# A change to a kernel

A Trainium2 kernel in raw Bass. Each change is traced through the code before it is run; then its result is given, and at the end why.

## The inputs

From the reference program:

~~~python
D_MODEL = 1024
BATCH = 1
SEQ = 256
DEPTH = 2
HEAD_DIM = 64
ROPE_THETA = 10000.0
RMS_EPS = 1e-6
QBLK = 128
NEG_INF = -1e30
GRID_W = 64
NA_HEADS = 8
NA_ROWS = 8
NA_COLS = 16
NA_WIDTH = NA_HEADS * HEAD_DIM
MLA_HEADS = 8
MLA_Q_RANK = 256
MLA_KV_RANK = 128
MLA_NOPE = 64
MLA_ROPE = 32
MLA_V = 64
DIL_PAIRS = ((128, 1), (512, 4), (2048, 16))
DIL_GROUPS = len(DIL_PAIRS)
DIL_HEADS = D_MODEL // HEAD_DIM
D_FF = 4 * D_MODEL
N_EVEN = (DEPTH + 1) // 2
N_ODD = DEPTH // 2
EVEN_IN = 3 * NA_WIDTH + MLA_Q_RANK + MLA_KV_RANK + MLA_ROPE
EVEN_MIX = NA_WIDTH + MLA_HEADS * MLA_V
ODD_IN = DIL_GROUPS * 3 * DIL_HEADS * HEAD_DIM
ODD_MIX = DIL_HEADS * HEAD_DIM
DEPTH_2 = 1
LRU_WIDTH = 512
LRU_HEADS = 8
LRU_HEAD_DIM = LRU_WIDTH // LRU_HEADS
LRU_CONV = 4
LRU_C = 8.0
MOBA_HEADS = 8
MOBA_HEAD_DIM = 64
MOBA_WIDTH = MOBA_HEADS * MOBA_HEAD_DIM
MOBA_BLOCK = 256
MOBA_TOPK = 3
MOBA_Q_CHUNK = 16
MEM_LEN = 256
XATTN_HEADS = 4
XATTN_HEAD_DIM = 128
N_BRANCH = 3
FFN_CONV = 3
def setup_inputs(seed=0):
    out = dict(first_inputs(seed))
    for name, value in second_inputs(seed + 1).items():
        if name != "x":
            out[name + "_2"] = value
    return out
def setup_inputs(seed=0):
    import zlib
    import numpy as np
    out = dict(_drawn_inputs(seed))
    spreads = {}
    factors = {'ev_q_norm': 4.441,
     'ev_kv_norm': 2.824,
     'mix_norm_gain_2': 3.376,
     'lru_b_a_2': 30.812,
     'lru_b_x_2': 8.0,
     'mem_norm_gain_2': 8.0,
     'ffn_norm_gain_2': 4.158,
     'ffn_conv_b_2': 5.937,
     'final_norm_gain_2': 8.071,
     'lru_conv_b_2': 3.485}
    for name, (base, spread) in spreads.items():
        noise = np.random.default_rng([zlib.crc32(name.encode()), seed]).standard_normal(out[name].shape)
        drawn = base * np.exp(spread * noise) if base else spread * noise
        out[name] = __import__('jax').numpy.asarray(drawn.astype(out[name].dtype))
    for name, factor in factors.items():
        out[name] = (out[name] * factor).astype(out[name].dtype)
    return out
~~~

## The kernel

This version passes the check below. Parts that the changes do not touch are left out, as marked.

~~~python
import numpy as np
import concourse.bass as bass
from concourse import mybir
from contextlib import ExitStack
F32 = mybir.dt.float32
F32R = mybir.dt.float32r
ALU = mybir.AluOpType
ACT = mybir.ActivationFunctionType
AX = mybir.AxisListType
P = 128
S = 256
D = 1024
# ... lines 13 to 15 left out
PARTS = 3
VECS = [("mix0", 8), ("mix1", 8), ("mlp0", 8), ("mlp1", 8), ("fin1", 8), ("mixb", 8), ("memg", 8),
        ("ffng", 8), ("qn", 2), ("kvn", 1), ("cw", 16), ("cb", 4), ("ba", 4), ("bx", 4),
        ("lam", 4)]
FVECS = [("fcw", 72), ("fcb", 24)]
def columns(vecs):
    at, out = 0, {}
# ... lines 23 to 70 left out
    def tell(self, sem, *events, by=1):
        n = self.count[sem.name] = self.count.get(sem.name, 0) + by
        for event in events:
            if self.rehearsing:
                assert event not in self.value, event
                self.value[event] = sem, n
            assert self.value[event] == (sem, n), event
        return sem, by
    def at(self, event):
        return self.value.get(event, (None, 0)) if self.rehearsing else self.value[event]
# ... lines 81 to 85 left out
        self.engine, self.seen = engine, {}
    def wait_ge(self, sem, value):
        if sem is not None and self.seen.get(sem.name, 0) < value:
            self.seen[sem.name] = value
            self.engine.wait_ge(sem, value)
BLEND = ([("gate", j) for j in range(8)] + [("branch", 0), ("gate", 8), ("branch", 1), ("gate", 9), ("branch", 2), ("gate", 10),
                                            ("gate", 11), ("branch", 3), ("branch", 4), ("branch", 5)])
def weight_plan(A):
    plan = []
    def add(name, w, k0, kc, c0, cols, split=True):
        plan.append((name, w[k0:k0 + kc * P, c0:c0 + cols].rearrange("(c p) n -> p c n", p=P), kc, cols, split))
# ... lines 97 to 109 left out
        for half in range(2):
# ... lines 111 to 150 left out
    for half in range(2):
# ... lines 152 to 154 left out
NA, MLA, DIL, MOBA, XA_ = "na", "mla", "dil", "moba", "xa"
# ... lines 156 to 200 left out
UQ, UKV = 8, 9
# ... lines 202 to 205 left out
def build(nc, A, out):
    with ExitStack() as ctx:
        def sb(name, shape, dtype=F32):
            return ctx.enter_context(nc.sbuf_tensor(name, shape, dtype))
        def sem(name):
            return ctx.enter_context(nc.semaphore(name))
        vat, nvec = columns(VECS)
        fat, nfvec = columns(FVECS)
        raw, wlo = [], []
# ... lines 215 to 218 left out
        whi = [sb(f"whi{i}", [P, 2048], F32R) for i in range(PARTS)]
        XT = sb("XT", [P, 8, S])
        XH, XL = sb("XH", [P, 8, S], F32R), sb("XL", [P, 8, S], F32R)
# ... lines 222 to 232 left out
        TA = [sb(f"TA{i}", [P, 512]) for i in range(2)]
        TB = [sb(f"TB{i}", [P, 512]) for i in range(2)]
        SQ = sb("SQ", [P, 3, 512])
        rows_ = TA[0][:, 0:384].rearrange("p (k n) -> p k n", k=3)
# ... lines 237 to 239 left out
        ident = sb("ident", [P, P])
        namask = sb("namask", [P, 64])
        V = sb("V", [P, nvec])
        FV = sb("FV", [P, nfvec])
# ... lines 244 to 246 left out
        s_product, s_score, s_turn, s_value = sem("s_product"), sem("s_score"), sem("s_turn"), sem("s_value")
        s_whi, s_xhi, s_act_out, s_exp, s_square, s_root, s_act = (sem(n) for n in (
            "s_whi", "s_xhi", "s_act_out", "s_exp", "s_square", "s_root", "s_act"))
        s_wlo, s_xlo, s_dve_out, s_max, s_soft, s_sum, s_dve = (sem(n) for n in (
# ... lines 251 to 260 stand in the diff
        assert len(plan) == SLABS
        bank_of, released = {}, {UQ: ["qpw"], UKV: [("product", "vm", 1)]}
        def f32(ap):
            return ap.bitcast(F32)
        def pair(ap):
            return ap.rearrange("p (m t) -> p m t", m=2)
        def twice(r):
            return r.unsqueeze(1).broadcast_to([P, 2, S])
# ... lines 269 to 277 left out
        def gain(name, c):
            return V[:, vat[name] + c:vat[name] + c + 1]
        def fcol(name, c):
            return FV[:, fat[name] + c:fat[name] + c + 1]
        def raw_of(n):
            _, _, kc, cols, _ = plan[n]
            return raw[n % RAW][:, 0:kc * cols].rearrange("p (c n) -> p c n", c=kc)
        def whi_of(n):
            _, _, kc, cols, _ = plan[n]
            return whi[split_at(n) % PARTS][:, 0:kc * cols].rearrange("p (c n) -> p c n", c=kc)
# ... lines 288 to 304 left out
        def acc(slot):
            return SQ[:, slot, :]
        xrow = big(0, 2048, 2)
# ... lines 308 to 315 left out
        QA, KA, VA = big(0, 1024, 4), big(1024, 1024, 4), big(2048, 1024, 2)
        CQ, CK, KR, QR = big(3072, 512, 2), big(3584, 256, 1), big(3840, 256), big(4096, 512, 2)
# ... lines 318 to 328 left out
        QKV = [[big(4608 * par + 512 * n, 512) for n in range(9)] for par in range(3)]
# ... lines 330 to 333 left out
        QB, KB, VB = big(2048, 1024, 4), big(3072, 1024, 4), big(4096, 1024, 2)
        QX, GT = big(5120, 1024, 4), big(6144, 6144, 24)
        XC, AR, UI, UM = (big(12288 + 1024 * n, 1024, 4) for n in range(4))
# ... lines 337 to 341 left out
        MG = big(14336, 2048, 8)
# ... lines 343 to 354 left out
        def o_ready(first):
            def last(c):
                return {EVEN: c, ODD: 8 + 2 * c + 1, LAST: 24 + c}[first]
            return [(OH[:, c, :], OL[:, c, :], ("ohi", last(c)), ("olo", last(c))) for c in range(8)]
        def y_ready():
            return [(YH[:, c, :], YL[:, c, :], "yhi", "ylo") for c in range(4)]
        def g_ready():
            return [(GH[:, c, :], GL[:, c, :], ("ghi", c // 2), ("glo", c // 2)) for c in range(8)]
# ... lines 363 to 369 stand in the diff
        def tensor(pe):
            once = Once(pe)
            used, turn_no = [None] * 8, [0]
            def bank(use):
                i = turn_no[0] % 8
                turn_no[0] += 1
                if used[i] is not None:
                    once.wait_ge(*at(("taken", *used[i])))
                used[i] = use
                bank_of[use] = i
                return ps[i]
            def product(to, l, r, event=None, first=True, last=True, late=False):
# ... lines 382 to 388 stand in the diff
                    m = pe.matmul(to, l[c][a], r[c][b], start=first and k == 0, stop=last and k == 3 * n - 1)
                if event is not None:
                    m.then_inc(*tell(s_product, event))
            def features(n, x, late=False, between=None):
                b = bank(("slab", n))
                for m in range(2):
                    if m and between is not None:
# ... lines 396 to 411 stand in the diff
                for p in range(4):
                    for a, z in ((0, 0), (1, 0), (0, 1)):
                        for c in (2 * p, 2 * p + 1):
                            for n in ns:
# ... lines 416 to 419 left out
                                    i = pe.matmul(b[n][:, m * S:m * S + S], h[a], x[c][z], start=m == c == a == z == 0,
                                                  stop=m == 1 and c == 7 and z == 1)
                                if c == 7 and z == 1:
# ... lines 423 to 433 stand in the diff
                b = bank(("root", name))
                once.wait_ge(*at("ones"))
                once.wait_ge(*at(("norm", name)))
# ... lines 437 to 443 left out
                m.then_inc(*tell(s_product, ("product", "root", name)))
            def turn_in(use, src, loaded, c2):
                b = bank(use)
                once.wait_ge(*at("ident"))
                once.wait_ge(*at(loaded))
                for c in range(2):
                    for t in range(2):
                        cc = 2 * c2 + c
                        m = pe.transpose(b[:, c * S + t * P:c * S + t * P + P], src[t][:, cc * P:(cc + 1) * P], ident[:, :])
                m.then_inc(*tell(s_product, ("product", *use)))
            def score_parts(u):
# ... lines 455 to 459 left out
                if kind == MLA:
                    r0, found = 32 * (n % 4), []
# ... lines 462 to 576 left out
            def keep_busy(n):
                once.wait_ge(*at("ones"))
                for _ in range(n):
                    pe.matmul(ps[7][:, 0:P], ones[:, :], ones[:, :], start=True, stop=True)
            keep_busy(5)
            for c2 in range(2):
                turn_in(("x", c2), [xrow[:, t, :] for t in range(2)], ("x", 0), c2)
# ... lines 584 to 602 stand in the diff
                released[4] = [("product", "slab", 4), ("kw", 1)]
                sums("nq", 1, n=2)
            def rotary_key():
                b = bank(("kr",))
# ... lines 607 to 610 left out
            def latent_queries():
                for j in range(2):
# ... lines 613 to 620 left out
                    mm.then_inc(*tell(s_product, ("product", "qn", j)))
                for j in range(2):
# ... lines 623 to 628 left out
                    mm.then_inc(*tell(s_product, ("product", "qr", j)))
            def latent_keys():
                for j in range(2):
# ... lines 632 to 638 left out
                    mm.then_inc(*tell(s_product, ("product", "kn", j)))
                for t in range(2):
                    b = bank(("vm", t))
                    once.wait_ge(*at(("raw", UKV)))
                    pe.matmul(b[:, :], CK[:, 0, t * P:(t + 1) * P], ukvv[:, :, 64:128], start=True, stop=True).then_inc(
                        *tell(s_product, ("product", "vm", t)))
            def memory(j):
                if j == 0:
                    sums("mem", 1, cols=True)
                (features if j < 2 else tokens)(MEM[j], mem_ready())
            def both_halves(n, x, k):
                project(n, x, k, 0)
                project(n, x, k, 1)
            o = o_ready(EVEN)
# ... lines 653 to 671 stand in the diff
                    k = (9, 11, 16, 18).index(s)
                    both_halves(EVO[k], o, k)
                if s in (10, 13, 15, 17):
                    memory((10, 13, 15, 17).index(s))
# ... lines 676 to 704 left out
            def lru_gate(n):
                for j in range(2):
# ... lines 707 to 714 left out
                    mm.then_inc(*tell(s_product, ("product", "lru", n, j)))
# ... lines 716 to 785 left out
        def scalar(act):
            once = Once(act)
            temp = [None]
            def high(n):
                if not split(n):
                    return
                before = split_at(n) - PARTS
                if before >= 0:
                    for event in released.get(before if before < 8 else before + 2, ()):
                        once.wait_ge(*at(event))
                once.wait_ge(*at(("raw", n)))
                act.activation(whi_of(n), raw_of(n), ACT.Copy, scale=1.0).then_inc(*tell(s_whi, ("whi", n)))
            def ahead(n):
                for k in ahead_of(n):
                    high(k)
            def square(norm, slot, i, x, ready, *more, scale=None, after=None):
                to = acc(slot) if i == 0 else acc(2)
                to = to[:, 0:x.shape[1] * S].rearrange("p (m t) -> p m t", t=S)
                if i and temp[0] is not None:
                    once.wait_ge(*at(temp[0]))
                if after is not None:
                    once.wait_ge(*at(after))
                once.wait_ge(*at(ready))
                if scale is None:
                    m = act.activation(to, x, ACT.Square)
                else:
                    for c in range(x.shape[1]):
                        m = act.activation(to[:, c, :], x[:, c, :], ACT.Square, scale=scale[c])
                m.then_inc(*tell(s_square, ("squared", norm, i), *more))
                if i:
                    temp[0] = ("summed", norm, i)
            def root(norm, slot, cols=False):
# ... lines 818 to 820 left out
            def gained(stage, c, g, *ready):
                for event in ready:
                    once.wait_ge(*at(event))
                act.activation(XH[:, c, :], XT[:, c, :], ACT.Copy, scale=g).then_inc(*tell(s_xhi, ("xhi", stage, c)))
            def gained_dilated(stage, c, g, *ready):
# ... lines 826 to 830 left out
                m.then_inc(*tell(s_xhi, ("xhi", stage, c)))
            def take(use, ready=()):
                once.wait_ge(*at(("product", *use)))
                for event in ready:
                    once.wait_ge(*at(event))
                return ps[bank_of.get(use, 0)]
            def tokens_out(n, dst, scale, *ready):
                b = take(("slab", n), ready)
                for t in range(2):
                    m = act.activation(dst(t), b[:, t * S:t * S + S], ACT.Copy, scale=scale[:, t:t + 1])
                m.then_inc(*tell(s_act_out, ("taken", "slab", n)))
            def exponentials(u):
# ... lines 843 to 847 left out
                for k, (lo, hi) in enumerate(parts_of(u)):
                    m = act.activation(SN[:, u % 3, lo:hi], src[:, lo:hi], ACT.Exp, bias=stat[:, u % 3, k:k + 1],
                                       scale=-1.0 if biased else 1.0, accum_out=stat[:, u % 3, 2 + k:3 + k])
                m.then_inc(*tell(s_exp, ("exp", u), *(() if biased else [("taken", "score", u)])))
            def probs(u):
# ... lines 853 to 856 left out
                act.activation(PT[:, u % 3, 0:w], ps[bank_of.get(("turn", u), 0)][:, 0:w], ACT.Copy, scale=1.0).then_inc(
                    *tell(s_act_out, ("probs", u), ("taken", "turn", u)))
            def outputs(g):
# ... lines 860 to 864 left out
                act.activation(h, v, ACT.Copy, scale=1.0).then_inc(*tell(s_xhi, ("ohi", g)))
# ... lines 866 to 872 left out
            def mlp(layer, norm, slot, follow):
                for j in range(16):
# ... lines 875 to 886 left out
                    act.activation(HH[:, 512 * j:512 * j + 512], TB[j % 2][:, :], ACT.Copy, scale=1.0).then_inc(
                        *tell(s_xhi, ("hhi", layer, j)))
                    if layer == 1 and j == 0:
                        once.wait_ge(*at("lam min"))
                        act.activation(L[1], L[0], ACT.Exp).then_inc(*tell(s_act, "lam exp"))
                for j in range(4):
# ... lines 893 to 923 stand in the diff
                    act.activation(MH[:, c, :], v[:, c % 2, :], ACT.Copy, scale=gain("memg", c)).then_inc(*tell(s_xhi, ("mhi", c)))
                square("mem", 1, c2, v, ("product", "mem", c2), after="ck")
# ... lines 926 to 942 stand in the diff
                        b = take(("qn", j))
                        act.activation(QN[:, 2 * j:2 * j + 2, :], pair(b[:, :]), ACT.Copy, scale=96.0 ** -0.5).then_inc(
                            *tell(s_act_out, ("taken", "qn", j)))
                if s == 5:
                    ahead(9)
                    for j in range(2):
                        b = take(("kn", j))
                        act.activation(KN[:, 2 * j:2 * j + 2, :], pair(b[:, :]), ACT.Copy, scale=1.0).then_inc(
                            *tell(s_act_out, ("taken", "kn", j)))
                    for t in range(2):
                        b = take(("vm", t))
# ... lines 954 to 959 stand in the diff
                    j = (10, 13, 15, 17).index(s)
                    if j == 0:
                        root("mem", 1, cols=True)
                    ahead(MEM[j])
                    if j >= 2:
                        tokens_out(MEM[j], lambda t: MV[:, t, 256 * (j - 2):256 * (j - 2) + 256], RS[:, 1, S:S + 2], ("root", "mem"))
# ... lines 966 to 976 left out
            act.dma_start(dmask, A["c_dmask"]).then_inc(*tell(s_dmask, by=16))
            act.dma_start(ropef, A["c_ropef"]).then_inc(*tell(s_dmask, "dmask", by=16))
            swaps = [0]
            def odd_slab(hb, i):
                n, (g, w) = SLAB_ODD + 9 * hb + i, ORDER[i]
                ahead(n)
                dst = QKV[hb % 3][3 * g + w]
                if w == 2:
# ... lines 985 to 987 left out
                    m.then_inc(*tell(s_act_out, ("taken", "slab", n), ("odd", hb, g, w)))
# ... lines 989 to 993 left out
                act.activation(TA[k][:, :], b[:, :], ACT.Copy, scale=1.0).then_inc(*tell(s_act_out, ("copied", n)))
# ... lines 995 to 1024 left out
            def lru_gate(n):
                dst, bl = ((AR, "ba"), (UI, "bx"))[n]
# ... lines 1027 to 1061 left out
            def branch(i):
                n, half = i // 2, i % 2
# ... lines 1064 to 1150 left out
        def vector(dve):
            once = Once(dve)
            def low(n):
                if not split(n) or pooled(n):
                    return
                once.wait_ge(*at(("raw", n)))
                once.wait_ge(*at(("whi", n)))
                dve.tensor_tensor(wlo_of(n), raw_of(n), f32(whi_of(n)), ALU.subtract).then_inc(*tell(s_wlo, ("wlo", n)))
            def ahead(n):
                for k in ahead_of(n):
                    low(k)
            def add_square(norm, slot, i, done=False, w=512):
                once.wait_ge(*at(("squared", norm, i)))
                if i > 1:
                    once.wait_ge(*at(("summed", norm, i - 1)))
                dve.tensor_tensor(acc(slot)[:, 0:w], acc(slot)[:, 0:w], acc(2)[:, 0:w], ALU.add).then_inc(
                    *tell(s_sum, ("summed", norm, i),))
                if done:
                    a = acc(slot)
                    once.wait_ge(*at(("summed", norm, i)))
                    dve.tensor_tensor(a[:, 0:S], a[:, 0:S], a[:, S:2 * S], ALU.add).then_inc(*tell(s_sum, ("norm", norm)))
            def take(use, ready=()):
                once.wait_ge(*at(("product", *use)))
                for event in ready:
                    once.wait_ge(*at(event))
                return ps[bank_of.get(use, 0)]
# ... lines 1177 to 1186 left out
            def gained(stage, c, g):
                once.wait_ge(*at(("xhi", stage, c)))
                dve.scalar_tensor_tensor(out=XL[:, c, :], in0=XT[:, c, :], scalar=g, in1=f32(XH[:, c, :]), op0=ALU.mult,
                                         op1=ALU.subtract).then_inc(*tell(s_xlo, ("xlo", stage, c)))
# ... lines 1191 to 1208 left out
            def maxima(u):
# ... lines 1210 to 1215 left out
                if kind in (NA, DIL, MOBA):
                    bias = biased(u)
                    for k, (lo, hi) in enumerate(parts_of(u)):
                        m = dve.tensor_tensor_reduce(out=SN[:, u % 3, lo:hi], in0=b[:, lo:hi], in1=bias(lo),
                                                     scale=-0.125 if kind == DIL else -1.0, scalar=3e38, op0=ALU.add, op1=ALU.min,
# ... lines 1221 to 1241 left out
            def outputs(g):
# ... lines 1243 to 1248 left out
                dve.tensor_tensor(l, v, f32(h), ALU.subtract).then_inc(*tell(s_xlo, ("olo", g), ("taken", "value", g)))
# ... lines 1250 to 1263 left out
            def onto(n, j, block):
                b = take(("onto", n, j))
                o = XT[:, 2 * block:2 * block + 2, :]
                dve.tensor_tensor(o, o, pair(b[:, :]), ALU.add).then_inc(*tell(s_dve_out, ("taken", "onto", n, j)))
                once.wait_ge(*at(("taken", "onto", n, j)))
            def onto_natural(n, j):
# ... lines 1270 to 1273 left out
                m.then_inc(*tell(s_dve_out, ("taken", "onto", n, j)))
                once.wait_ge(*at(("taken", "onto", n, j)))
            def down(name, n0, ns, factor, j):
                for s in range(ns):
                    ahead(n0 + ns * j + s)
                for m in range(2):
                    o, t = XT[:, 2 * j + m, :], TA[m][:, 0:S]
                    b = take(("down", name, j, m))
                    dve.tensor_tensor(t, b[:, 0:S], factor, ALU.mult).then_inc(*tell(s_dve_out, ("taken", "down", name, j, m)))
                    once.wait_ge(*at(("taken", "down", name, j, m)))
                    dve.tensor_tensor(o, o, t, ALU.add).then_inc(*tell(s_dve, *([("xt", "down", name, j)] if m else [])))
                once.wait_ge(*at(("xt", "down", name, j)))
            def mlp(layer, norm, slot, follow, beside):
                r = RS[:, slot, 0:S]
                for j in range(16):
# ... lines 1289 to 1296 left out
                    if j == 8:
                        dve.tensor_tensor(r, r, r, ALU.mult).then_inc(*tell(s_dve, ("square root", norm)))
# ... lines 1299 to 1305 left out
                    dve.tensor_tensor(HL[:, 512 * j:512 * j + 512], z, f32(HH[:, 512 * j:512 * j + 512]), ALU.subtract).then_inc(
                        *tell(s_xlo, ("hlo", layer, j)))
                    beside(j)
                once.wait_ge(*at(("square root", norm)))
                for j in range(4):
                    down(layer, W2[layer], 4, r, j)
                    follow(j)
            dve.memset(ones[:, :], 1.0).then_inc(*tell(s_dve, "ones"))
            b = take(("mixgain",))
            dve.tensor_copy(V[:, 0:16], b[:, 0:16]).then_inc(*tell(s_dve_out, ("taken", "mixgain")))
            def first_low(half):
                c = slice(4 * half, 4 * half + 4)
# ... lines 1318 to 1346 stand in the diff
                for m in range(2):
                    i = dve.scalar_tensor_tensor(out=QA[:, 2 * j + m, :].rearrange("p (r c) -> p r c", c=64),
                                                 in0=turned(b[:, m * S:m * S + S]), scalar=0.125, in1=turned(r0),
                                                 op0=ALU.mult, op1=ALU.mult)
                i.then_inc(*tell(s_dve_out, ("taken", "slab", 5 * j)))
            def first_keys(j):
                b = take(("slab", 5 * j + 1))
                dve.tensor_tensor(KA[:, 2 * j:2 * j + 2, :], pair(b[:, :]), twice(r0), ALU.mult).then_inc(
                    *tell(s_dve_out, ("taken", "slab", 5 * j + 1)))
            low(2)
            mean("n0", 0, 8, cols=True)
# ... lines 1358 to 1371 stand in the diff
                inverse("nq", 1)
                for c in range(2):
                    i = dve.scalar_tensor_tensor(out=CQ[:, c, :], in0=CQ[:, c, :], scalar=gain("qn", c), in1=RS[:, 1, 0:S],
                                                 op0=ALU.mult, op1=ALU.mult)
                i.then_inc(*tell(s_dve, "cq"))
            def rotary_key():
                t = TA[1]
                b = take(("kr",), ["roper"])
# ... lines 1380 to 1385 left out
                dve.tensor_tensor(KR, KR, r0, ALU.mult).then_inc(*tell(s_dve, "kr"))
# ... lines 1387 to 1399 left out
            def memory_low(c2):
                v = pair(ps[bank_of.get(("mem", c2), 0)][:, :])
                once.wait_ge(*at(("mhi", 2 * c2 + 1)))
                once.wait_ge(*at(("squared", "mem", c2)))
                for c in (2 * c2, 2 * c2 + 1):
                    dve.scalar_tensor_tensor(out=ML[:, c, :], in0=v[:, c % 2, :], scalar=gain("memg", c), in1=f32(MH[:, c, :]),
                                             op0=ALU.mult, op1=ALU.subtract).then_inc(
# ... lines 1407 to 1409 left out
            def memory(j):
# ... lines 1411 to 1414 left out
                if j < 2:
                    b = take(("slab", MEM[j]))
                    dve.tensor_tensor(MK[:, 2 * j:2 * j + 2, :], pair(b[:, :]), twice(RS[:, 1, 0:S]), ALU.mult).then_inc(
                        *tell(s_dve_out, ("taken", "slab", MEM[j])))
# ... lines 1419 to 1435 stand in the diff
                if s == 5:
                    ahead(9)
                if s in (9, 11, 16, 18):
                    k = (9, 11, 16, 18).index(s)
# ... lines 1440 to 1453 left out
            once.wait_ge(*at(("summed", "n2", 3)))
            a, b = (acc(1)[:, c * S:c * S + S].rearrange("p (n a t) -> p t a n", a=8, t=2) for c in range(2))
            dve.tensor_tensor(acc(2)[:, 0:S].rearrange("p (t a n) -> p t a n", t=2, a=8), a, b, ALU.add).then_inc(
                *tell(s_sum, ("norm", "n2")))
            rotated, pending = [0], [None]
            def rotate():
# ... lines 1460 to 1463 left out
                dst = QKV[hb % 3][3 * g + w]
                once.wait_ge(*at(("sine", k)))
                once.wait_ge(*at(("taken", "slab", SLAB_ODD + 9 * hb + ORDER.index((g, w)))))
                dve.tensor_tensor(dst, dst, TB[k % 2][:, :], ALU.add).then_inc(*tell(s_dve, ("odd", hb, g, w), ("rotated", k)))
            def odd_slab(hb, i):
# ... lines 1469 to 1483 left out
                dve.tensor_tensor(pair(QKV[hb % 3][3 * g + w]), pair(b[:, :]), twice(RP[:, 0:S]), ALU.mult).then_inc(
# ... lines 1485 to 1559 left out
                dve.tensor_tensor(rb, b[:, 0:S + 2], ra, ALU.mult).then_inc(*tell(s_dve_out, ("taken", "root", "n5")))
# ... lines 1561 to 1567 left out
                dve.tensor_tensor(rb, rb, ra, ALU.mult).then_inc(*tell(s_dve, "both"))
# ... lines 1569 to 1604 left out
            for n in range(12):
# ... lines 1606 to 1611 left out
                else:
                    j, which = (n - 4) // 4, (n - 4) % 4
                    if which != 2:
                        dst, by = ((QB, 0.125), (KB, 1.0), None, (QX, 128.0 ** -0.5))[which]
# ... lines 1616 to 1632 left out
            def branch(i):
                n, half = i // 2, i % 2
                once.wait_ge(*at(("gates", n)))
                for j in range(2):
                    q = 2 * half + j
                    b = take(("branch", i, j))
                    dst, g = MG[:, 2 * q:2 * q + 2, :], GT[:, 8 * n + 2 * q:8 * n + 2 * q + 2, :]
                    if n == 0:
                        dve.tensor_tensor(dst, pair(b[:, :]), g, ALU.mult).then_inc(*tell(s_dve_out, ("taken", "branch", i, j)))
# ... lines 1642 to 1644 left out
                    dve.tensor_tensor(t, pair(b[:, :]), g, ALU.mult).then_inc(*tell(s_dve_out, ("taken", "branch", i, j)))
# ... lines 1646 to 1693 left out
                dve.tensor_tensor(s0, pair(b[:, :]), twice(r6), ALU.mult).then_inc(*tell(s_dve_out, ("taken", "slab", FF + 2 * j)))
# ... lines 1695 to 1765 left out
        def gpsimd(pool):
            once = Once(pool)
            def low(n):
                if not split(n) or not pooled(n):
                    return
                once.wait_ge(*at(("raw", n)))
                once.wait_ge(*at(("whi", n)))
                lo, r, hi = wlo[n % RAW], raw[n % RAW], whi[split_at(n) % PARTS]
                for q in range(4):
                    v = slice(512 * q, 512 * q + 512)
                    m = pool.tensor_tensor(lo[:, v], r[:, v], f32(hi[:, v]), ALU.subtract)
                m.then_inc(*tell(s_pool_wlo, ("wlo", n)))
            def ahead(n):
                for k in ahead_of(n):
                    low(k)
            def add_square(norm, slot, i, done=False):
                once.wait_ge(*at(("squared", norm, i)))
                if i > 1:
                    once.wait_ge(*at(("summed", norm, i - 1)))
                a = acc(slot)
                pool.tensor_tensor(a, a, acc(2), ALU.add).then_inc(*tell(s_pool_sum, ("summed", norm, i)))
                if done:
                    once.wait_ge(*at(("summed", norm, i)))
                    pool.tensor_tensor(a[:, 0:S], a[:, 0:S], a[:, S:2 * S], ALU.add).then_inc(*tell(s_pool_sum, ("norm", norm)))
# ... lines 1790 to 1822 left out
            def odd_slab(hb, i):
# ... lines 1824 to 1831 left out
                pool.tensor_tensor(z, z, twice(RP[:, S:512]), ALU.mult).then_inc(*tell(s_pool, ("sine", k)))
# ... lines 1833 to 1847 left out
            for n in range(12):
                ahead(IN2 + n)
                if n == 6:
                    once.wait_ge(*at(("summed", "n5", 3)))
                    pool.dma_start(alibi, A["c_alibi"]).then_inc(*tell(s_alibi, "alibi", by=16))
# ... lines 1853 to 1876 left out
        def sync(sp):
            once = Once(sp)
            def load(n):
                if n >= RAW:
                    for event in released.get(n - RAW, ()):
                        once.wait_ge(*at(event))
                sp.dma_start(raw_of(n), plan[n][1]).then_inc(*tell(s_raw[n % RAW], ("raw", n), by=16))
            def vec(k, row, src, *events):
                row -= 0 if k else 16
# ... lines 1886 to 1903 stand in the diff
                            ("cb", A["lru_conv_b_2"][0]), ("lam", A["lru_lambda_2"][0])):
                vec(0, vat[nm], cols_of(src))
            vec(0, vat["mlp0"], A["norm_mlp"].rearrange("l (c p) -> (l c) p", p=P))
            vec(0, vat["cw"], A["lru_conv_w_2"][0].rearrange("k (c p) -> (k c) p", p=P))
            vec(0, vat["ba"], A["lru_b_a_2"][0].rearrange("(c a) j -> c (a j)", a=2))
# ... lines 1909 to 1915 stand in the diff
            for n in range(5, SLABS):
                load(n)
                if n == FF + 2:
                    once.wait_ge(*at(("glo", 3)))
                    g = A["final_norm_gain_2"]
                    sp.dma_start(G2, bass.AP(g.tensor, g.offset, [[0, P], [1, D]])).then_inc(*tell(s_gain, "last gain", by=16))
            for t, q in ((0, 0), (0, 1), (1, 0)):
                once.wait_ge(*at(("row", t, q)))
                sp.dma_start(out[0, t * P:(t + 1) * P, 512 * q:512 * q + 512], YR[:, t, 512 * q:512 * q + 512]).then_inc(
# ... lines 1925 to 1968 left out
~~~

## The check

Each version is built for the chip and then run in the instruction-level simulator with its race detector on. The run must end, and the outputs must be finite and agree with the reference within bounds. A version can fail by a data race, a semaphore race, a deadlock, NaN or inf, wrong values, a read of memory that it has not written, or a refusal by the build. The simulator fills memory that was never written with NaN and refuses most reads of bytes that still belong to an earlier tile.

## Change 1, to the kernel above

~~~diff
--- before.py
+++ after.py
@@ -251,10 +251,10 @@
             "s_wlo", "s_xlo", "s_dve_out", "s_max", "s_soft", "s_sum", "s_dve"))
         s_pool_wlo, s_pool_sum, s_pool = sem("s_pool_wlo"), sem("s_pool_sum"), sem("s_pool")
         s_raw = [sem(f"s_raw{i}") for i in range(RAW)]
-        s_x = [sem(f"s_x{i}") for i in range(2)]
+        s_x, s_half = ([sem(f"{n}{i}") for i in range(2)] for n in ("s_x", "s_half"))
         s_swap = [sem(f"s_swap{i}") for i in range(2)]
-        s_bias, s_half, s_mem, s_vec, s_roper, s_namask, s_lruw, s_out, s_ident, s_dmask, s_alibi, s_mix, s_gain, s_rows = (sem(n) for n in (
-            "s_bias", "s_half", "s_mem", "s_vec", "s_roper", "s_namask", "s_lruw", "s_out", "s_ident", "s_dmask", "s_alibi", "s_mix", "s_gain", "s_rows"))
+        s_bias, s_mem, s_vec, s_roper, s_namask, s_lruw, s_out, s_ident, s_dmask, s_alibi, s_mix, s_gain, s_rows = (sem(n) for n in (
+            "s_bias", "s_mem", "s_vec", "s_roper", "s_namask", "s_lruw", "s_out", "s_ident", "s_dmask", "s_alibi", "s_mix", "s_gain", "s_rows"))
         tally = Tally()
         tell, at = tally.tell, tally.at
         plan = weight_plan(A)
@@ -363,7 +363,7 @@
         def w_halves(n, c0, cols):
             hi, lo = whi_of(n), wlo_of(n)
             return [(hi[:, c, c0:c0 + cols], lo[:, c, c0:c0 + cols], ("whi half", n) if c < 4 else ("whi", n),
-                     ("wlo half", n) if c < 4 else ("wlo", n)) for c in range(8)]
+                     ("wlo half", n) if c < 4 and n == 0 else ("wlo", n)) for c in range(8)]
         def w_ready(n, kc, c0, cols):
             hi, lo = whi_of(n), wlo_of(n)
             return [(hi[:, c, c0:c0 + cols], lo[:, c, c0:c0 + cols], ("whi", n), ("wlo", n)) for c in range(kc)]
@@ -382,7 +382,7 @@
                 n = len(l)
                 terms = [(c, a, b) for c in range(n) for a, b in ((0, 0), (1, 0), (0, 1))]
                 if late:
-                    terms = [(c, a, b) for a, b in ((0, 0), (0, 1), (1, 0)) for c in range(n)]
+                    terms = [(c, a, b) for a, b in ((0, 0), *(((1, 0), (0, 1)) if late == "right" else ((0, 1), (1, 0)))) for c in range(n)]
                 for k, (c, a, b) in enumerate(terms):
                     once.wait_ge(*at(l[c][2 + a]))
                     once.wait_ge(*at(r[c][2 + b]))
@@ -396,16 +396,33 @@
                         between()
                     product(b[:, m * S:m * S + S], w_ready(n, len(x), m * P, P), x, ("product", "slab", n) if m else None, late=late)
                 released[n] = [("product", "slab", n)]
-            def first_features(x):
-                b, w = bank(("slab", 0)), [w_halves(0, m * P, P) for m in range(2)]
-                order = [(c, a, z, m) for q in (range(4), range(4, 8)) for a, z in ((0, 0), (0, 1)) for c in q for m in range(2)]
-                order += [(c, 1, 0, m) for c in range(8) for m in range(2)]
-                for k, (c, a, z, m) in enumerate(order):
-                    once.wait_ge(*at(w[m][c][2 + a]))
-                    once.wait_ge(*at(x[c][2 + z]))
-                    i = pe.matmul(b[:, m * S:m * S + S], w[m][c][a], x[c][z], start=k == 0, stop=k == len(order) - 1)
-                i.then_inc(*tell(s_product, ("product", "slab", 0)))
-                released[0] = [("product", "slab", 0)]
+            def first_features(x, rest):
+                b = [bank(("slab", 0))]
+                w = [[w_halves(n, m * P, P) for m in range(2)] for n in range(2)]
+                def add(n, chunks, a, z, first=False, last=False):
+                    for c in chunks:
+                        for m in range(2):
+                            h = w[n][m][c]
+                            once.wait_ge(*at(h[2 + a]))
+                            once.wait_ge(*at(x[c][2 + z]))
+                            i = pe.matmul(b[n][:, m * S:m * S + S], h[a], x[c][z], start=first and m == 0 and c == chunks[0],
+                                          stop=last and m == 1 and c == chunks[-1])
+                    if last:
+                        i.then_inc(*tell(s_product, ("product", "slab", n)))
+                        released[n] = [("product", "slab", n)]
+                front, back, all_ = range(4), range(4, 8), range(8)
+                add(0, front, 0, 0, first=True)
+                rest()
+                add(0, front, 0, 1)
+                add(0, front, 1, 0)
+                add(0, back, 0, 0)
+                add(0, back, 0, 1)
+                b.append(bank(("slab", 1)))
+                add(1, front, 0, 0, first=True)
+                add(0, back, 1, 0, last=True)
+                add(1, back, 0, 0)
+                add(1, all_, 0, 1)
+                add(1, all_, 1, 0, last=True)
             def features_by_chunks(ns, x):
                 b = {n: bank(("slab", n)) for n in ns}
                 w = {(n, m): w_ready(n, 8, m * P, P) for n in ns for m in range(2)}
@@ -423,11 +440,11 @@
                                     i.then_inc(*tell(s_product, ("product", "slab", n)))
                 for n in ns:
                     released[n] = [("product", "slab", n)]
-            def tokens(n, x):
+            def tokens(n, x, late=False):
                 b = bank(("slab", n))
                 for t in range(2):
                     xt = [(h[:, t * P:t * P + P], l[:, t * P:t * P + P], mh, ml) for h, l, mh, ml in x]
-                    product(b[:, t * S:t * S + S], xt, w_ready(n, len(x), 0, S), ("product", "slab", n) if t else None)
+                    product(b[:, t * S:t * S + S], xt, w_ready(n, len(x), 0, S), ("product", "slab", n) if t else None, late=late)
                 released[n] = [("product", "slab", n)]
             def sums(name, slot, n=1, cols=False, dilated=False):
                 a = acc(2 if dilated else slot)
@@ -584,19 +601,20 @@
             b = bank(("mixgain",))
             once.wait_ge(*at("mixrows"))
             pe.transpose(b[:, 0:16], rows_[0:16, 2, :], ident[0:16, 0:16]).then_inc(*tell(s_product, ("product", "mixgain")))
-            keep_busy(2)
-            for c2 in range(2, 4):
-                turn_in(("x", c2), [xrow[:, t, :] for t in range(2)], ("x", 1), c2)
-            keep_busy(3)
+            keep_busy(6)
+            def rest():
+                for c2 in range(2, 4):
+                    turn_in(("x", c2), [xrow[:, t, :] for t in range(2)], ("x", 1), c2)
             x = x_ready("mix0")
-            first_features(x)
-            features(1, x, late=True)
+            first_features(x, rest)
             sums("n0", 0, cols=True)
-            tokens(2, x)
-            for k, n in ((0, nvec - 16), (1, nfvec)):
-                b = bank(("vec", k))
-                once.wait_ge(*at("vec"))
-                pe.transpose(b[:, 0:n], rows_[0:n, k, :], ident[0:n, 0:n]).then_inc(*tell(s_product, ("product", "vec", k)))
+            tokens(2, x, late="right")
+            features(3, x, late=True)
+            def vectors():
+                for k, n in ((0, nvec - 16), (1, nfvec)):
+                    b = bank(("vec", k))
+                    once.wait_ge(*at("vec"))
+                    pe.transpose(b[:, 0:n], rows_[0:n, k, :], ident[0:n, 0:n]).then_inc(*tell(s_product, ("product", "vec", k)))
             def latent_kv():
                 b = bank(("slab", 4))
                 product(b[:, 0:S], w_ready(4, 8, 0, P), x, ("product", "slab", 4))
@@ -653,19 +671,20 @@
             for s in range(19):
                 attend(EVEN, 16, s)
                 if s == 0:
-                    features(3, x)
+                    vectors()
+                    latent_kv()
                 if s == 1:
-                    latent_kv()
+                    features(5, x, late=True)
                 if s == 2:
-                    features(5, x)
                     rotary_key()
                 if s == 3:
                     features(6, x)
-                    tokens(7, x)
                 if s == 4:
                     latent_queries()
                 if s == 5:
                     latent_keys()
+                if s == 6:
+                    tokens(7, x)
                 if 5 <= s < 9:
                     turn_in(("mem", s - 5), mrow, "mem", s - 5)
                 if s in (9, 11, 16, 18):
@@ -893,31 +912,49 @@
                     for s in range(4):
                         ahead(W2[layer] + 4 * j + s)
                     follow(j)
-            def first_high(half):
+            def first_high(n, half):
                 c = slice(4 * half, 4 * half + 4)
-                once.wait_ge(*at(("raw half", 0) if half == 0 else ("raw", 0)))
-                act.activation(whi_of(0)[:, c, :], raw_of(0)[:, c, :], ACT.Copy, scale=1.0).then_inc(
-                    *tell(s_whi, ("whi", 0) if half else ("whi half", 0)))
+                once.wait_ge(*at(("raw half", n) if half == 0 else ("raw", n)))
+                act.activation(whi_of(n)[:, c, :], raw_of(n)[:, c, :], ACT.Copy, scale=1.0).then_inc(
+                    *tell(s_whi, ("whi", n) if half else ("whi half", n)))
+            def first_part(c):
+                v = pair(take(("x", c // 2))[:, :])
+                act.activation(XH[:, c, :], v[:, c % 2, :], ACT.Copy, scale=gain("mix0", c)).then_inc(*tell(s_xhi, ("xhi", "mix0", c)))
+            def x_out(c2):
+                v = pair(take(("x", c2), [("xlo", "mix0", 2 * c2 + 1)])[:, :])
+                act.activation(XT[:, 2 * c2:2 * c2 + 2, :], v, ACT.Copy, scale=1.0).then_inc(*tell(s_act_out, ("taken", "x", c2)))
+            act.dma_start(ident[:, :], A["c_ident"]).then_inc(*tell(s_ident, "ident", by=16))
             act.dma_start(rows_[0:16, 2, :], A["norm_mix"].rearrange("l (c p) -> (l c) p", p=P)).then_inc(*tell(s_mix, "mixrows", by=16))
-            act.dma_start(ident[:, :], A["c_ident"]).then_inc(*tell(s_ident, "ident", by=16))
             once.wait_ge(*at("ones"))
             act.activation(GG[:, 0:1], ones[:, 0:1], ACT.Copy, scale=1.0)
             x0 = [XT[:, 2 * j:2 * j + 2, :] for j in range(4)]
             once.wait_ge(*at(("taken", "mixgain")))
-            for c2 in range(3):
-                for c in (2 * c2, 2 * c2 + 1):
-                    gained("mix0", c, gain("mix0", c), ("taken", "x", c2))
-                if c2 >= 1:
-                    first_high(c2 - 1)
-            high(1)
+            first_part(0)
+            first_high(0, 0)
+            x_out(0)
+            first_part(4)
+            first_part(5)
+            first_high(0, 1)
+            x_out(1)
+            first_high(1, 0)
+            first_high(1, 1)
+            x_out(2)
+            x_out(3)
             for c2 in range(4):
-                square("n0", 0, c2, x0[c2], ("taken", "x", c2))
+                if c2 == 3:
+                    once.wait_ge(*at(("summed", "n0", 1)))
+                once.wait_ge(*at(("taken", "x", c2)))
+                act.activation(acc((0, 2, 1, 2)[c2]), XT[:, 2 * c2:2 * c2 + 2, :].rearrange("p m t -> p (m t)"), ACT.Square).then_inc(
+                    *tell(s_square, ("squared", "n0", c2)))
+            temp[0] = ("summed", "n0", 3)
             high(2)
             r0c = RS[:, 0, S:S + 2]
             root("n0", 0, cols=True)
-            ahead(1)
-            ahead(2)
+            high(3)
+            high(4)
             tokens_out(2, lambda t: VA[:, t, 0:256], r0c, ("root", "n0"))
+            high(5)
+            square("nq", 1, 0, CQ, ("taken", "slab", 3), ("norm", "nq"))
             def memory_high(c2):
                 v = pair(take(("mem", c2), [("taken", "vm", 1), "qr", ("taken", "vec", 1)])[:, :])
                 for c in (2 * c2, 2 * c2 + 1):
@@ -926,17 +963,13 @@
             for s in range(19):
                 attend(EVEN, 16, s)
                 if s == 0:
-                    ahead(3)
-                    square("nq", 1, 0, CQ, ("taken", "slab", 3), ("norm", "nq"))
-                if s == 1:
-                    ahead(4)
+                    high(6)
                     root("nq", 1)
                     square("nk", 1, 0, CK, ("taken", "slab", 4), ("norm", "nk"), after="cq")
                 if s == 2:
-                    ahead(5)
                     root("nk", 1)
                 if s == 3:
-                    tokens_out(7, lambda t: VA[:, t, 256:512], r0c, ("root", "n0"))
+                    high(7)
                 if s == 4:
                     ahead(8)
                     for j in range(2):
@@ -954,6 +987,8 @@
                         act.activation(VM[:, t, :], b[:, :], ACT.Copy, scale=1.0).then_inc(*tell(s_act_out, ("taken", "vm", t)))
                 if 5 <= s < 9:
                     memory_high(s - 5)
+                if s == 6:
+                    tokens_out(7, lambda t: VA[:, t, 256:512], r0c, ("root", "n0"))
                 if s in (9, 11, 16, 18):
                     ahead(EVO[(9, 11, 16, 18).index(s)])
                 if s in (10, 13, 15, 17):
@@ -1318,29 +1353,32 @@
                 once.wait_ge(*at(("whi", 0) if half else ("whi half", 0)))
                 dve.tensor_tensor(wlo_of(0)[:, c, :], raw_of(0)[:, c, :], f32(whi_of(0)[:, c, :]), ALU.subtract).then_inc(
                     *tell(s_wlo, ("wlo", 0) if half else ("wlo half", 0)))
-            def first_gained(c2):
-                once.wait_ge(*at(("taken", "x", c2)))
-                for c in (2 * c2, 2 * c2 + 1):
-                    gained("mix0", c, gain("mix0", c))
-            def first_high_parts(c2):
-                once.wait_ge(*at(("taken", "x", c2)))
-                for c in (2 * c2, 2 * c2 + 1):
-                    dve.tensor_scalar(XH[:, c, :], XT[:, c, :], gain("mix0", c), None, ALU.mult).then_inc(*tell(s_dve, ("xhi", "mix0", c)))
-            for c2 in range(4):
-                b = take(("x", c2))
-                dve.tensor_copy(XT[:, 2 * c2:2 * c2 + 2, :], pair(b[:, :])).then_inc(*tell(s_dve_out, ("taken", "x", c2)))
-                if c2 == 0:
-                    once.wait_ge(*at(("taken", "mixgain")))
-                if c2 in (1, 2):
-                    first_gained(c2 - 1)
-            first_high_parts(3)
-            first_gained(2)
-            first_gained(3)
+            def first_part(c):
+                v = pair(take(("x", c // 2), [("taken", "mixgain")])[:, :])
+                dve.tensor_scalar(XH[:, c, :], v[:, c % 2, :], gain("mix0", c), None, ALU.mult).then_inc(*tell(s_dve, ("xhi", "mix0", c)))
+            def first_rest(c):
+                v = pair(take(("x", c // 2))[:, :])
+                once.wait_ge(*at(("xhi", "mix0", c)))
+                dve.scalar_tensor_tensor(out=XL[:, c, :], in0=v[:, c % 2, :], scalar=gain("mix0", c), in1=f32(XH[:, c, :]),
+                                         op0=ALU.mult, op1=ALU.subtract).then_inc(*tell(s_xlo, ("xlo", "mix0", c)))
+            for c in (1, 2, 3):
+                first_part(c)
+            for c in range(4):
+                first_rest(c)
             first_low(0)
+            for c in (6, 7):
+                first_part(c)
+            for c in range(4, 8):
+                first_rest(c)
             first_low(1)
             low(1)
             for i in range(1, 4):
-                add_square("n0", 0, i, i == 3)
+                once.wait_ge(*at(("squared", "n0", i)))
+                if i > 1:
+                    once.wait_ge(*at(("summed", "n0", i - 1)))
+                dve.tensor_tensor(acc(0), acc(0), acc((0, 2, 1, 2)[i]), ALU.add).then_inc(*tell(s_sum, ("summed", "n0", i)))
+            once.wait_ge(*at(("summed", "n0", 3)))
+            dve.tensor_tensor(SQ[:, 0, 0:S], SQ[:, 0, 0:S], SQ[:, 0, S:2 * S], ALU.add).then_inc(*tell(s_sum, ("norm", "n0")))
             r0 = RS[:, 0, 0:S]
             def first_queries(j):
                 b = take(("slab", 5 * j))
@@ -1358,14 +1396,16 @@
             inverse("n0", 0, cols=True)
             first_queries(0)
             first_keys(0)
-            ahead(1)
-            ahead(2)
-            for k, dst, n in ((0, V[:, 16:nvec], nvec - 16), (1, FV[:, :], nfvec)):
-                b = take(("vec", k))
-                dve.tensor_copy(dst, b[:, 0:n]).then_inc(*tell(s_dve_out, ("taken", "vec", k)))
-            once.wait_ge(*at(("taken", "vec", 1)))
+            low(3)
+            low(4)
+            b = take(("slab", 3))
+            dve.tensor_tensor(CQ, pair(b[:, :]), twice(r0), ALU.mult).then_inc(*tell(s_dve_out, ("taken", "slab", 3)))
+            def vectors():
+                for k, dst, n in ((0, V[:, 16:nvec], nvec - 16), (1, FV[:, :], nfvec)):
+                    b = take(("vec", k))
+                    dve.tensor_copy(dst, b[:, 0:n]).then_inc(*tell(s_dve_out, ("taken", "vec", k)))
+                once.wait_ge(*at(("taken", "vec", 1)))
             def latent_kv():
-                ahead(4)
                 b = take(("slab", 4))
                 dve.tensor_tensor(CK[:, 0, :], b[:, 0:S], r0, ALU.mult).then_inc(*tell(s_dve_out, ("taken", "slab", 4)))
                 mean("nq", 1, 2)
@@ -1419,17 +1459,17 @@
             for s in range(19):
                 attend(EVEN, 16, s, lambda: memory_low(s - 6) if 6 <= s < 10 else None)
                 if s == 0:
-                    b = take(("slab", 3))
-                    dve.tensor_tensor(CQ, pair(b[:, :]), twice(r0), ALU.mult).then_inc(*tell(s_dve_out, ("taken", "slab", 3)))
-                    ahead(3)
+                    low(5)
+                    vectors()
+                    latent_kv()
                 if s == 1:
-                    latent_kv()
+                    low(6)
                 if s == 2:
-                    ahead(5)
                     first_queries(1)
                     rotary_key()
                 if s == 3:
                     first_keys(1)
+                    low(7)
                 if s == 4:
                     ahead(8)
                     latent_rotary()
@@ -1886,18 +1926,22 @@
                 sp.dma_start(rows_[row:row + src.shape[0], k, :], src).then_inc(*tell(s_vec, *events, by=16))
             def cols_of(src):
                 return src.rearrange("(c p) -> c p", p=P)
+            def load_half(n, h):
+                c = slice(4 * h, 4 * h + 4)
+                sp.dma_start(raw_of(n)[:, c], plan[n][1][:, c]).then_inc(*tell(*((s_raw[n], ("raw", n)) if h else (s_half[n], ("raw half", n))), by=16))
             for h in range(2):
                 for t in range(2):
                     sp.dma_start(xrow[:, t, 512 * h:512 * h + 512], A["x"][0, t * P:(t + 1) * P, 512 * h:512 * h + 512]).then_inc(
                         *tell(s_x[h], *([("x", h)] if t else []), by=16))
-            sp.dma_start(raw_of(0)[:, 0:4], plan[0][1][:, 0:4]).then_inc(*tell(s_half, ("raw half", 0), by=16))
-            sp.dma_start(raw_of(0)[:, 4:8], plan[0][1][:, 4:8]).then_inc(*tell(s_raw[0], ("raw", 0), by=16))
-            load(1)
+                load_half(0, h)
+            for h in range(2):
+                load_half(1, h)
             load(2)
+            sp.dma_start(namask[:, :], A["c_namask"]).then_inc(*tell(s_namask, "namask", by=16))
             for r in range(2):
                 sp.dma_start(BW[64 * r:64 * r + 64], bias_rows(r)).then_inc(*tell(s_bias, *(["bias"] if r else []), by=16))
-            sp.dma_start(namask[:, :], A["c_namask"]).then_inc(*tell(s_namask, "namask", by=16))
             load(3)
+            load(4)
             for nm, src in (("fin1", A["norm_final"]), ("mixb", A["mix_norm_gain_2"][0]),
                             ("memg", A["mem_norm_gain_2"][0]), ("ffng", A["ffn_norm_gain_2"][0]),
                             ("qn", A["ev_q_norm"][0]), ("kvn", A["ev_kv_norm"][0]),
@@ -1909,7 +1953,6 @@
             vec(0, vat["bx"], A["lru_b_x_2"][0].rearrange("(c a) j -> c (a j)", a=2))
             vec(1, fat["fcw"], A["ffn_conv_w_2"][0].rearrange("k (c p) -> (k c) p", p=P))
             vec(1, fat["fcb"], cols_of(A["ffn_conv_b_2"][0]), "vec")
-            load(4)
             sp.dma_start(roper, A["c_roper"]).then_inc(*tell(s_roper, "roper", by=16))
             for t in range(2):
                 sp.dma_start(mrow[t], A["mem_2"][0, t * P:(t + 1) * P, :]).then_inc(*tell(s_mem, *(["mem"] if t else []), by=16))
~~~

### Trace

1. Hunks in order.
   - Semaphores: `s_half` becomes a list of two.
   - `w_halves`: the "wlo half" event is used only for n == 0.
   - `product`: `late == "right"` swaps the last two term groups.
   - `first_features`: slabs 0 and 1 are interleaved in two PSUM banks, with `rest()` (the transposes x2 and x3) inside.
   - PE order: `features(3)` comes before the attend loop. `vectors` and `latent_kv` go to s=0, slab 5 to s=1, slab 6 stays at s=3, slab 7 goes to s=6.
   - ACT: `first_high(n, half)`, `first_part`, `x_out`, squares over acc slots 0,2,1,2, and explicit `high(3..7)`.
   - DVE: `first_part`, `first_rest`, new sums, explicit `low(3..7)`.
   - SP: half loads of slabs 0 and 1, and `load(4)` earlier.

2. Half loads. `load_half(1, 0)` adds 16 to `s_half[1]`; `load_half(1, 1)` adds 16 to `s_raw[1]`. Each DMA has a semaphore apart from its other half, so the full 16 means that half has landed. DVE `low(1)` reads all of raw 1 and waits only on `("raw", 1)` and `("whi", 1)`. Is the front half covered? ACT `first_high(1, 0)` waits on `("raw half", 1)` before the activation, and `("whi", 1)` is counted after it on `s_whi`. The chain holds. `s_x[h]` reaches 32 for two DMAs, and the wait is for 32.

3. PE banks by `turn_no % 8`: x0=0, x1=1, mixgain=2, slab0=3, x2=4, x3=5, slab1=6, root n0=7, slab2=0, slab3=1. `keep_busy` writes ps[7] only before root n0. Slab2 waits for `("taken", "x", 0)`, now told by ACT `x_out(0)`. That event must follow DVE's reads of bank 0: `x_out` waits on `("xlo", "mix0", 1)`, and DVE tells it after `first_part(1)`, `first_rest(0)` and `first_rest(1)`. For x3, xlo 7 follows parts 6 and 7 likewise. The release is sound.

4. Accumulation flags. Slab 0 starts at c=0, m=0 only. That clears the bits of the whole 2 KiB bank, so the m=1 half's first write at c=0 overwrites. Slab 1 does the same in bank 6. Both groups are open together but in different banks, and the transposes in `rest()` go to banks 4 and 5. Each slab receives the terms (0,0), (0,1), (1,0) over c=0..7: slab 0 as front/back for each, slab 1 as front, back, all, all. That is 48 matmuls each, none missing. Stop falls on m=1, c=7.

5. Does the start-up order block? PE's first group needs whi half 0 and xhi 0..3. ACT gives xhi 0, then `first_high(0, 0)`; DVE gives xhi 1, 2, 3. ACT `x_out(0)` needs xlo 1, which needs only xhi 0 and 1. PE then runs x2 and x3. ACT parts 4 and 5 follow, then high 0 back, and `x_out(1)` on xlo 3. DVE rests 4..7 need xhi 4 and 5, before ACT's `x_out(2)` and `x_out(3)`. PE's slab 1 needs `("wlo", 1)`, told by `low(1)` after `first_low(1)`. For n=1 the condition `n == 0` avoids the untold "wlo half" event. No cycle.

6. Bank sharing. ACT `first_part(0)` reads bank 0, columns 0..255, while DVE `first_part(1)` reads columns 256..511 of the same bank. Both wait only for the transpose and the mix gain, so they may overlap. The Trainium skill's PSUM page says that two reads of one bank and quadrant by ScalarE and VectorE raise a collision on silicon. The check here is the simulator with a race detector; two reads have no data order to violate. Whether it models a read-read collision is not printed. This stays the main risk. Parts 5 (ACT) and rest 4 (DVE) on bank 4 have the same shape.

7. Squares. c2=0 writes acc 0, c2=1 acc 2, c2=2 acc 1, c2=3 acc 2 after `("summed", "n0", 1)`. DVE adds acc 2, acc 1, acc 2, waiting on each squared event and the prior sum. Squared 0 is earlier on `s_square`, so i=1 covers it. The final fold waits for summed 3. The shape [P,512] matches the rearranged XT. nq later writes acc 1 only after root n0, which follows norm n0.

8. XT was DVE's own; ACT writes it now. DVE's later `onto` has already waited on `("squared", "n0", 3)`, which ACT counts after all four `x_out`. XH and XL now come from PSUM, with the same values.

9. Is an xrow alias hit? QA and KA cover big 0..2047, where xrow lies. DVE waits for product x3 before `first_queries`, so the reads are over.

10. Explicit `high(3..7)` and `low(3..7)` replace `ahead(1..5)`. The body of `ahead_of` is left out. `low(5)`, `low(6)` and `low(7)` stand at DVE s=0, 1, 3, ahead of PE's uses at s=1, 3, 6.

11. Vectors and latents. DVE copies V at s=0 before `latent_kv` reads `gain("qn", c)`. `memory_high` waits on `("taken", "vec", 1)`. ACT root nq at s=0 depends on PE `latent_kv` at s=0, which needs whi 4 and wlo 4, made before the loop. Square nk waits on "cq", which DVE tells within `latent_kv` at s=0. Acyclic. Whether attend(0) touches TA[0], which holds the rows, is left out.

12. Slab 7 at s=6. Nineteen steps for 16 units suggest a value lag of three, so head 4's values fall at s=7 or later, after `tokens_out(7, ...)` at s=6. `load(7+RAW)` now waits for product slab 7. With RAW of 5 or more this is slab 12 or later, needed from about s=9; with RAW=4, `ahead(9)` at s=5 would want slab 11 and could hang. RAW is left out. The loop `range(5, SLABS)` starting after the unguarded loads fits five or more, without proving it. `r0c` in RS slot 0 is not rewritten by nq, nk or mem, which use slot 1.

13. `tokens(2, x, late="right")` runs (0,0), (1,0), (0,1): all three terms, one bank, each half complete before the next half's start.

14. Weighing: no printed line shows a fault that is certain. The riskiest new access is ACT's and DVE's shared reading of the x banks; its release to PE is closed by `take(("x", c2), [("xlo", "mix0", 2 * c2 + 1)])`, and both accesses are reads. Second is the later slab 7. The forecast is a pass, with a bank conflict or a hang as the alternatives.

Verdict before the run: it passes the check (chance of passing: 73 in 100).

### Result

The version failed with a data race.

~~~text
PsumBankConflict: PSUM bank conflict (core 0): Activation READ(ps0) and the earlier DVE READ(ps0) both use PSUM bank 0, partitions 0-31, and nothing orders them: the earlier instruction is DVE instruction #3 and engine Activation is only synchronized with DVE instructions through #2.
Prior Instruction I-2326 : DVE TensorScalarPtr wait:S[s_dve_out]>=1 out=[dt.float32r@XH_set+256:[[2048, 128], [1, 256]]] in=[dt.float32@ps0_set+256:[[512, 128], [1, 256]], dt.float32@V_set+1:[[99, 128], [1, 1]]] op0=AluOpType.mult reverse0=False op1=AluOpType.bypass reverse1=False apply_transpose=False is_tensor_scalar_addr=False is_scalar_tensor_tensor=False is_tensor_tensor_scan=False negate_second_output=False  update:S[s_dve]++1
Current Instruction I-808 : ACT Activation wait:S[s_product]>=1 out=[dt.float32r@XH_set:[[2048, 128], [1, 256]]] in=[dt.float32@ps0_set:[[512, 128], [1, 256]], 0, dt.float32@V_set:[[99, 128], [1, 1]], 0] func=ActivationFunctionType.Copy  update:S[s_xhi]++1
~~~

## Trying a fix

Step 6 found this conflict: Activation I-808 is `first_part(0)` on `ps0` and DVE I-2326, instruction #3, is `first_part(1)`. A repair can order both reads. The same slip is `first_rest(4)` beside `first_part(5)`; DVE waits on xhi 0 and 5 cure both.

~~~diff
--- before.py
+++ after.py
@@ -1362,6 +1362,8 @@
                 dve.scalar_tensor_tensor(out=XL[:, c, :], in0=v[:, c % 2, :], scalar=gain("mix0", c), in1=f32(XH[:, c, :]),
                                          op0=ALU.mult, op1=ALU.subtract).then_inc(*tell(s_xlo, ("xlo", "mix0", c)))
-            for c in (1, 2, 3):
+            for c in (2, 3):
                 first_part(c)
+            once.wait_ge(*at(("xhi", "mix0", 0)))
+            first_part(1)
             for c in range(4):
                 first_rest(c)
@@ -1369,4 +1371,5 @@
             for c in (6, 7):
                 first_part(c)
+            once.wait_ge(*at(("xhi", "mix0", 5)))
             for c in range(4, 8):
                 first_rest(c)
~~~

DVE now reads bank x0 only after xhi 0 and bank x2 only after xhi 5; every `x_out` already follows the last DVE read of its bank. ACT reaches both events using only the mix gain and xlo 1, told earlier by DVE, so no cycle appears. Telling xhi 1 after 2 and 3 only shifts counts. The left-out attend code and the later slab 7 remain the risk of a hidden fault. Chance of passing: 83 in 100.

The patched version passed the check.

The run confirms that the patched version passes; it was not run on a chip. Both waits cure the shared reads and give up only those two overlaps. No run tested the xhi 5 wait alone. The forecast's "using only the mix gain and xlo 1" is false: xhi 5 also needs raw half 0 and the x2 transposes, which follow xhi 0 to 3 on PE. All come earlier, so no cycle forms.

## Why change 1 failed

The rule that decides the case is that of the Trainium skill's PSUM page: two engines on one bank and quadrant collide, reads against reads and disjoint columns included. Before the change DVE alone read the x banks, and ACT read XT after `("taken", "x", c2)`. A chip would be harmed if the reads overlap: the page reports PSUM_COLLISION, status 1004 and mostly wrong data in colliding readers. That overlap was not run here.

The trace in hindsight. Step 6 had the pair and the rule, then set them aside with "two reads have no data order to violate" and called the simulator's model unprinted. The rule goes by bank, not by data order. The change also visibly removed the evacuation by one engine, `dve.tensor_copy(XT[:, 2 * c2:2 * c2 + 2, :], pair(b[:, :]))`. Both were there to see before the run.

Step 14 repeated the error: "no printed line shows a fault that is certain" is false, and "both accesses are reads" does not excuse the pair. The release to PE that it names is sound, but that wait does not order `first_part(0)` against `first_part(1)`.

Step 5's "needs only xhi 0 and 1" is also short: DVE's queue is in order, so `("xlo", "mix0", 1)` comes after `first_part(2)` and `first_part(3)` as well, which wait for the transposes of x1. This makes no cycle.

Step 12's doubt about the later slab 7 is not borne out: the patched version keeps that order and passed.

To carry over. When a change lets ScalarE and VectorE both access one PSUM bank in the same 32-partition quadrant, look for a wait between the two engines' accesses even if both only read and the columns are disjoint. A wait that protects the bank's next TensorE write need not order the two readers.
